# A change to a kernel

A Trainium2 kernel in Tile. Each change is traced through the code before it is run; then its result is given, and at the end why.

## The inputs

From the reference program:

~~~python
D_MODEL = 1024
BATCH = 1
SEQ = 256
DEPTH = 2
DEC_BATCH = 8
DEC_SEQ = 8
PAST_LEN = 2048
PAGE_SIZE = 128
MIX_W = D_MODEL
SSM_W = MIX_W // 2
SSM_P = 16
SSM_G = SSM_W // SSM_P
SSM_N = 64
ATTN_W = MIX_W - SSM_W
HEAD_DIM = 64
N_HEADS = ATTN_W // HEAD_DIM
N_KV = 2
GRP = N_HEADS // N_KV
KV_W = N_KV * HEAD_DIM
IN_W = SSM_W + ATTN_W + 2 * KV_W
WINDOW = 128
D_FF = 2816
PLE_DIM = 256
EPS = 1e-6
NEG_INF = -1e30
DT_MIN = 1e-3
DT_MAX = 1e-1
kernel_name = 'hymba_s5_swa_sink_macaron_step'
F32 = jnp.float32
_drawn_inputs = setup_inputs
def setup_inputs(seed: int = 0) -> dict:
    key = jax.random.key(seed)
    ks = iter(jax.random.split(key, 48))
    def nrm(shape, scale=1.0):
        return jax.random.normal(next(ks), shape, F32) * scale
    def gain(shape):
        return 1.0 + nrm(shape, 0.05)
    L = DEPTH
    inp = {}
    inp['x_prompt'] = nrm((BATCH, SEQ, D_MODEL))
    inp['x_sample'] = nrm((DEC_BATCH, DEC_SEQ, D_MODEL))
    inp['cache_k'] = nrm((L, DEC_BATCH, WINDOW, N_KV, HEAD_DIM))
    inp['cache_v'] = nrm((L, DEC_BATCH, WINDOW, N_KV, HEAD_DIM))
    inp['state_ssm_re'] = nrm((L, DEC_BATCH, SSM_G, SSM_N), 0.5)
    inp['state_ssm_im'] = nrm((L, DEC_BATCH, SSM_G, SSM_N), 0.5)
    inp['p_prompt'] = nrm((L, BATCH, SEQ, PLE_DIM))
    inp['p_sample'] = nrm((L, DEC_BATCH, DEC_SEQ, PLE_DIM))
    inp['ffn1_norm'] = gain((L, D_MODEL))
    inp['ffn1_w_gate'] = nrm((L, D_MODEL, D_FF), D_MODEL ** -0.5)
    inp['ffn1_w_up'] = nrm((L, D_MODEL, D_FF), D_MODEL ** -0.5)
    inp['ffn1_w_down'] = nrm((L, D_FF, D_MODEL), D_FF ** -0.5)
    inp['mix_norm'] = gain((L, D_MODEL))
    inp['w_in'] = nrm((L, D_MODEL, IN_W), D_MODEL ** -0.5)
    inp['ssm_lam_re'] = -0.5 + nrm((L, SSM_G, SSM_N), 0.01)
    inp['ssm_lam_im'] = jnp.pi * jnp.arange(SSM_N, dtype=F32) + nrm((L, SSM_G, SSM_N), 0.01)
    inp['ssm_log_dt'] = jax.random.uniform(next(ks), (L, SSM_G), F32, math.log(DT_MIN), math.log(DT_MAX))
    inp['ssm_b_re'] = nrm((L, SSM_G, SSM_N, SSM_P), (2 * SSM_P) ** -0.5)
    inp['ssm_b_im'] = nrm((L, SSM_G, SSM_N, SSM_P), (2 * SSM_P) ** -0.5)
    inp['ssm_c_re'] = nrm((L, SSM_G, SSM_P, SSM_N), (2 * SSM_N) ** -0.5)
    inp['ssm_c_im'] = nrm((L, SSM_G, SSM_P, SSM_N), (2 * SSM_N) ** -0.5)
    inp['ssm_d'] = nrm((L, SSM_W))
    inp['ssm_w_glu'] = nrm((L, SSM_W, SSM_W), SSM_W ** -0.5)
    inp['ssm_out_norm'] = gain((L, SSM_W))
    inp['attn_sinks'] = nrm((L, N_HEADS), 0.5)
    inp['attn_out_norm'] = gain((L, ATTN_W))
    inp['w_out'] = nrm((L, MIX_W, D_MODEL), MIX_W ** -0.5)
    inp['ffn2_norm'] = gain((L, D_MODEL))
    inp['ffn2_w_gate'] = nrm((L, D_MODEL, D_FF), D_MODEL ** -0.5)
    inp['ffn2_w_up'] = nrm((L, D_MODEL, D_FF), D_MODEL ** -0.5)
    inp['ffn2_w_down'] = nrm((L, D_FF, D_MODEL), D_FF ** -0.5)
    inp['ple_norm'] = gain((L, D_MODEL))
    inp['ple_w_gate'] = nrm((L, D_MODEL, D_MODEL), D_MODEL ** -0.5)
    inp['ple_w_proj'] = nrm((L, PLE_DIM, D_MODEL), PLE_DIM ** -0.5)
    inp['final_norm'] = gain((D_MODEL,))
    return inp
def setup_inputs(seed=0):
    import zlib
    import numpy as np
    out = dict(_drawn_inputs(seed))
    spreads = {}
    factors = {'ssm_lam_re': 17.569, 'attn_sinks': 3.283, 'ffn2_norm': 3.256, 'ple_norm': 32.742}
    for name, (base, spread) in spreads.items():
        noise = np.random.default_rng([zlib.crc32(name.encode()), seed]).standard_normal(out[name].shape)
        drawn = base * np.exp(spread * noise) if base else spread * noise
        out[name] = __import__('jax').numpy.asarray(drawn.astype(out[name].dtype))
    for name, factor in factors.items():
        out[name] = (out[name] * factor).astype(out[name].dtype)
    return out
~~~

## The kernel

This version passes the check below. Parts that the changes do not touch are left out, as marked.

~~~python
import math
from contextlib import ExitStack, nullcontext
import numpy as np
import concourse.bass as bass
import concourse.mybir as mybir
from concourse._compat import with_exitstack
from concourse.masks import make_identity
F32 = mybir.dt.float32
F32R = mybir.dt.float32r
AF = mybir.ActivationFunctionType
OP = mybir.AluOpType
AX = mybir.AxisListType
PSUM = bass.MemoryType.PSUM
DRAM = bass.MemoryType.DRAM
L = 2
P = 128
T = 320
TP = 256
D = 1024
KD = 8
FF = 22
HALVES = ((0, 12), (12, 22))
EPS = 1e-6
NC = 40
G = 32
NPRM = 44
SN = 107
STAT = (0, 107, 213)
PF = 2
WB = 4
MIXSEQ = 'w0 q0 p2 p3 u p8 e p9 v p4 i0 s0 p5 i1 r0 t0 s1 f0 x p6 i2 r1 w1 m0 f1 s2 p7 i3 r2 t1 m1 y0 f2 s3 z0 r3 y0 t2 m2 f3 z1 y0 w2 y1 m3 s4 z2 y1 f4 s5 y1 t3 w3 z3 m4 f5 y2 y2 z4 y2 y3 m5 y3 y3 a z5 z6 g0 g1 A0 n z7 A1 A2 S0 S1 S2 A3 S3'
ABUFS = {"s": 2, "p": 2, "qs": 1, "kc": 1, "vc": 1, "sx": 2, "pj": 1}
PBUFS = {"pa": 2, "pt": 3, "pc": 2, "po": 1}
KCUT = 7
NB = 32
NWARM = 14
LATER = 18
FAFTER = (5, 3, 4)
MAFTER = 2
PAFTER = 1
WTAG = ('pt', 'pt', 'pc', 'pc', 'po', 'pt', 'pc', 'pc')
@with_exitstack
def hybrid_step_kernel(ctx: ExitStack, tc, I, O):
    nc = tc.nc
    V, S, PE, PO = nc.vector, nc.scalar, nc.tensor, nc.gpsimd
    cpool = ctx.enter_context(tc.tile_pool(name="const", bufs=1))
    xpool = ctx.enter_context(tc.tile_pool(name="xres", bufs=1))
    wpool = ctx.enter_context(tc.tile_pool(name="wts", bufs=3))
    big = ctx.enter_context(tc.tile_pool(name="big", bufs=10))
    tab = ctx.enter_context(tc.tile_pool(name="tab", bufs=5))
    aux = ctx.enter_context(tc.tile_pool(name="aux", bufs=1))
    sm = ctx.enter_context(tc.tile_pool(name="small", bufs=1))
    pp_ = ctx.enter_context(tc.tile_pool(name="psum", bufs=1, space=PSUM))
    dram = ctx.enter_context(tc.tile_pool(name="scr", bufs=1, space=DRAM))
    uid = [0]
    def nm(s):
        uid[0] += 1
        return f"{s}_{uid[0]}"
    def bigt(shape, dt=F32):
        return big.tile(shape, dt, name=nm("big"), tag="big")
    def auxt(tag, shape):
        return aux.tile(shape, F32, name=nm(tag), tag=tag, bufs=ABUFS[tag])
    def pst(tag):
        return pp_.tile([P, 512], F32, name=nm(tag), tag=tag, bufs=PBUFS[tag])
    def pct():
        return pst("pc")[:, :T]
    def cp(out, in_):
        S.activation(out, in_, AF.Copy)
    xa = xpool.tile([P, 8, T], F32, name="xa")
    x = [xa[:, m, :] for m in range(8)]
    prm = cpool.tile([P, L * NPRM + 8], F32, name="prm")
    first = [wpool.tile([P, 1024], F32, name=nm("wr"), tag="wr", bufs=4) for _ in range(2)]
# ... lines 73 to 77 left out
        for raw, src in zip(first, firstw):
            headdma.append(nc.sync.dma_start(raw[:, 256 * q : 256 * q + 256],
                                             src[:, 256 * q : 256 * q + 256]).ins)
    zf = sm.tile([P, T], F32, name="zf", tag="ft", bufs=3)
    V.memset(zf, 0.0)
    zr_ = sm.tile([P, T], F32R, name="zr", tag="ft", bufs=3)
# ... lines 84 to 87 left out
    ident = cpool.tile([P, P], F32, name="ident")
    make_identity(nc, ident)
    ones = cpool.tile([P, 1], F32, name="ones")
    PO.memset(ones, 1.0)
    mhalf = cpool.tile([SN, 3], F32, name="mhalf")
    PO.memset(mhalf, -0.5)
    econ = cpool.tile([P, G], F32, name="econ")
    PO.memset(econ, math.e)
    maskp = cpool.tile([P, 384], F32, name="maskp")
    masks = cpool.tile([P, 384], F32, name="masks")
    sinkp = cpool.tile([P, L, 8], F32, name="sinkp")
    sinks = cpool.tile([P, L], F32, name="sinks")
    warm = cpool.tile([P, 1], F32, name="warm")
    S.activation(warm, ones, AF.Copy)
    GF1, GMIX, GF2, GPLE, GSSM, GATT, GDD = 0, 8, 16, 24, 32, 36, 40
    def gcol(l, off, m):
        c = l * NPRM + off + m
        return prm[:, c : c + 1]
# ... lines 106 to 135 left out
    lastdma = []
    def step(side):
        if side is not None:
            with tc.issue_after(lastwl[-1]), tc.issue_after(lastpool[-1]), tc.issue_after(lastdma[-1]):
                next(side, None)
    def wsplit(h, lo, raw, c):
        S.activation(h[:, c], raw[:, c], AF.Copy)
        lastwl.append(V.tensor_tensor(lo[:, c], raw[:, c], h[:, c].bitcast(F32),
                                      op=OP.subtract).ins)
    def wfetch():
        nxt = next(wsrc, None)
        if nxt is None:
            return
        src, n = nxt
        raw = wpool.tile([P, 1024], F32, name=nm("wr"), tag="wr", bufs=4)
        lastdma.append(nc.sync.dma_start(raw[:, :n], src).ins)
        h = wpool.tile([P, 1024], F32R, name=nm("wh"), tag="wh", bufs=WB)
        lo = wpool.tile([P, 1024], F32R, name=nm("wl"), tag="wl", bufs=WB)
        wsplit(h, lo, raw, slice(0, n))
        wready.append((h, lo))
    def wtake():
        while len(wready) < PF + 1:
            k = len(wready)
            wfetch()
            if len(wready) == k:
                break
        return wready.pop(0)
    waiting, held = [], []
    def mm3(ps, h, lo, off, pairs, start, stop):
        n = len(pairs)
        for k, (xh, xl) in enumerate(pairs):
            c = slice((off + k) * P, (off + k + 1) * P)
            with tc.issue_after(held[0]) if held else nullcontext():
                PE.matmul(ps, h[:, c], xh, start=start and k == 0, stop=False)
                PE.matmul(ps, h[:, c], xl, start=False, stop=False)
                mm = PE.matmul(ps, lo[:, c], xh, start=False, stop=stop and k == n - 1)
            if held:
                held[1] -= 3
# ... lines 174 to 180 left out
    class Norm:
        def __init__(self, nb, gain, split=True, pre=1.0):
            self.nb, self.gain, self.split, self.pre = nb, gain, split, pre
            self.acc = None
            self.sums = []
            self.h, self.l = [], []
        def add(self, m, src):
            if self.split:
                self.cut(m, src)
            self.stat(src, last=not self.split and m == self.nb - 1)
        def stat(self, src, mul=None, add=None, last=False):
            first = self.acc is None
            if first:
                self.acc = sm.tile([P, T], F32, name=nm("acc"), tag="acc", bufs=2)
            sq = self.acc if first else sm.tile([P, T], F32, name=nm("sq"), tag="sq", bufs=2)
            if mul is None:
                S.activation(sq, src, AF.Square, scale=self.pre)
            else:
                mul.tensor_tensor(sq, src, src, op=OP.mult)
            if last:
                self.sums.append(sq)
            elif not first:
                (add or V).tensor_tensor(self.acc, self.acc, sq, op=OP.add)
        def cut(self, m, src, scaled=None):
            if m % 4 == 0:
                self.h.append(bigt([P, 4, T], F32R))
                self.l.append(bigt([P, 4, T], F32R))
            h, lo = self.h[m // 4][:, m % 4, :], self.l[m // 4][:, m % 4, :]
            g = self.gain(m)
            if scaled is None:
                S.activation(h, src, AF.Copy, scale=g)
                V.scalar_tensor_tensor(lo, src, g, h.bitcast(F32), op0=OP.mult, op1=OP.subtract)
            else:
                V.scalar_tensor_tensor(src, src, g, scaled, op0=OP.mult, op1=OP.mult)
                S.activation(h, src, AF.Copy)
                V.tensor_tensor(lo, src, h.bitcast(F32), op=OP.subtract)
        def pairs(self):
            return [
                (self.h[m // 4][:, m % 4, :], self.l[m // 4][:, m % 4, :])
                for m in range(self.nb)
            ]
        def finish(self, then=None, hold=0):
            ps = pst("pa")
            for c, t0 in enumerate(STAT):
                sums = [self.acc] + self.sums
                for i, a in enumerate(sums):
                    mm = PE.matmul(ps[:SN, c : c + 1], a[:, t0 : t0 + SN], ones, start=i == 0,
                              stop=i == len(sums) - 1)
            ms = sm.tile([SN, 3], F32, name=nm("ms"), tag="ms", bufs=2)
            V.tensor_scalar(ms, ps[:SN, :3], 1.0 / (self.nb * P), EPS, op0=OP.mult, op1=OP.add)
            r4 = sm.tile([SN, 3], F32, name=nm("r4"), tag="r4", bufs=2)
            lastpool.append(PO.tensor_tensor(r4, ms, mhalf, op=OP.pow).ins)
            if then is None:
                return self.spread(r4)
            def later():
                pr = self.spread(r4)
                r = sm.tile([P, T], F32, name=nm("r"), tag="r", bufs=2)
                if self.pre == 1.0:
                    V.tensor_copy(r, pr)
                else:
                    V.tensor_scalar(r, pr, self.pre, None, op0=OP.mult)
                then(r)
            waiting.append([hold or LATER, later])
            if hold:
                held[:] = [mm.ins, hold]
        def spread(self, r4):
            pr = pst("pa")
            for c, t0 in enumerate(STAT):
                PE.transpose(pr[:, t0 : t0 + SN], r4[:, c : c + 1].to_broadcast([SN, P]),
                             ident[:SN, :SN])
            return pr[:, :T]
    def ffn(l, idx, pre, post, side=None, after=3, head=False):
# ... lines 253 to 255 left out
        def got(v):
            nonlocal r
            r = v
        if after < 5:
            S.activation(warm, pre.acc[:, 0:1], AF.Silu)
        for hi_, (m0, m1) in enumerate(HALVES):
            at = []
            def act(m, pg, pu):
                t = sm.tile([P, T], F32, name=nm("ft"), tag="ft", bufs=3)
                V.tensor_tensor(t, pg, r, op=OP.mult)
                S.activation(t, t, AF.Silu)
                a = sm.tile([P, T], F32, name=nm("fa"), tag="fa", bufs=2)
                V.tensor_tensor(a, pu, t, op=OP.mult)
                if (m - m0) % 2 == 0:
                    at.append(bigt([P, 2, 2, T], F32R))
                h, lo = at[-1][:, m % 2, 0, :], at[-1][:, m % 2, 1, :]
                S.activation(h, a, AF.Copy)
                V.tensor_tensor(lo, a, h.bitcast(F32), op=OP.subtract)
                step(side)
# ... lines 275 to 307 left out
            for mo in range(8):
# ... lines 309 to 313 left out
                t = sm.tile([P, T], F32, name=nm("fd"), tag="ft", bufs=3)
# ... lines 315 to 319 left out
    wb_d = [dram.tile([4, P, 1024], F32, name=f"wbd{l}") for l in range(L)]
    wc_d = [dram.tile([4, P, 1024], F32, name=f"wcd{l}") for l in range(L)]
    kt_d = [dram.tile([512, 240], F32, name=f"ktd{l}") for l in range(L)]
    tt_d = [dram.tile([P, 4096], F32, name=f"ttd{l}") for l in range(L)]
    gtab = []
    TWO_PI = 2.0 * math.pi
# ... lines 326 to 328 left out
    MAGIC = 12582912.0
    def st(name, shape=(P, G), bufs=1):
        return sm.tile(list(shape), F32, name=nm(name), tag=name, bufs=bufs)
    def cmul(orr, oi, ar, ai, br, bi, shape):
        t1 = st("cm1", (P, 4, G))
        t2 = st("cm2", (P, 4, G))
        n = shape[1]
        V.tensor_tensor(t1[:, :n], ar, br, op=OP.mult)
        V.tensor_tensor(t2[:, :n], ai, bi, op=OP.mult)
        V.tensor_tensor(orr, t1[:, :n], t2[:, :n], op=OP.subtract)
        t3 = st("cm3", (P, 4, G))
        t4 = st("cm4", (P, 4, G))
        V.tensor_tensor(t3[:, :n], ar, bi, op=OP.mult)
        V.tensor_tensor(t4[:, :n], ai, br, op=OP.mult)
        V.tensor_tensor(oi, t3[:, :n], t4[:, :n], op=OP.add)
    def powers(pr, pi):
        PO.memset(pr[:, 0, :], 1.0)
        PO.memset(pi[:, 0, :], 0.0)
        for m in (1, 2, 4):
            shp = [P, m, G]
            cmul(pr[:, m + 1 : 2 * m + 1, :], pi[:, m + 1 : 2 * m + 1, :],
                 pr[:, m : m + 1, :].to_broadcast(shp), pi[:, m : m + 1, :].to_broadcast(shp),
                 pr[:, 1 : m + 1, :], pi[:, 1 : m + 1, :], shp)
    def prep(l):
        yield
        lam = st("lam", (P, 3, G))
        nc.sync.dma_start(lam, I["lam"][l])
        lr, li, ld = lam[:, 0], lam[:, 1], lam[:, 2]
        bt = auxt("kc", [P, 2, G, 16])
        nc.sync.dma_start(bt, I["bt"][l])
        ct = auxt("vc", [P, 2, G, 16])
        nc.sync.dma_start(ct, I["ct"][l])
        pr, pi = st("pwr", (P, 9, G)), st("pwi", (P, 9, G))
        dt = st("dt")
        PO.tensor_tensor(dt, econ, ld, op=OP.pow)
        zr, zi = st("zr"), st("zi")
        PO.tensor_tensor(zr, lr, dt, op=OP.mult)
        PO.tensor_tensor(zi, li, dt, op=OP.mult)
        er = st("er")
        PO.tensor_tensor(er, econ, zr, op=OP.pow)
        yield
        if l == 0:
            zt = auxt("sx", [P, 4, 112])
# ... lines 372 to 385 left out
        V.tensor_scalar(zi, zi, 0.5, None, op0=OP.mult)
        h2 = st("h2")
        V.tensor_tensor(h2, zi, zi, op=OP.mult)
# ... lines 389 to 393 left out
        V.scalar_tensor_tensor(sn, sn, 1.0, zi, op0=OP.add, op1=OP.mult)
# ... lines 395 to 397 left out
        V.tensor_scalar(cs, cs, 1.0, None, op0=OP.add)
        t = st("pt")
        V.tensor_tensor(t, sn, sn, op=OP.mult)
# ... lines 401 to 404 left out
        V.scalar_tensor_tensor(us, sn, 2.0, cs, op0=OP.mult, op1=OP.mult)
# ... lines 406 to 425 left out
        V.tensor_tensor(t, uc, uc, op=OP.mult)
        V.tensor_tensor(er, us, us, op=OP.mult)
        V.tensor_tensor(t, t, er, op=OP.add)
# ... lines 429 to 450 left out
        am = st("am")
        V.tensor_scalar(am, pr[:, 1, :], -1.0, None, op0=OP.add)
        den, d2 = st("den"), st("d2")
        V.tensor_tensor(den, lr, lr, op=OP.mult)
        V.tensor_tensor(d2, li, li, op=OP.mult)
        V.tensor_tensor(den, den, d2, op=OP.add)
        V.reciprocal(den, den)
        qr, qi, q2 = st("qr"), st("qi"), st("q2")
        V.tensor_tensor(qr, am, lr, op=OP.mult)
        V.tensor_tensor(q2, pi[:, 1, :], li, op=OP.mult)
        V.tensor_tensor(qr, qr, q2, op=OP.add)
        V.tensor_tensor(qr, qr, den, op=OP.mult)
        V.tensor_tensor(qi, pi[:, 1, :], lr, op=OP.mult)
        V.tensor_tensor(q2, am, li, op=OP.mult)
        V.tensor_tensor(qi, qi, q2, op=OP.subtract)
        V.tensor_tensor(qi, qi, den, op=OP.mult)
        shb = [P, G, 16]
        bb = auxt("sx", [P, 2, G, 16])
        tb = auxt("s", [P, G, 16])
        qrb, qib = qr.unsqueeze(2).to_broadcast(shb), qi.unsqueeze(2).to_broadcast(shb)
        V.tensor_tensor(bb[:, 0], bt[:, 0], qrb, op=OP.mult)
        V.tensor_tensor(tb, bt[:, 1], qib, op=OP.mult)
        V.tensor_tensor(bb[:, 0], bb[:, 0], tb, op=OP.subtract)
        V.tensor_tensor(bb[:, 1], bt[:, 1], qrb, op=OP.mult)
        V.tensor_tensor(tb, bt[:, 0], qib, op=OP.mult)
        V.tensor_tensor(bb[:, 1], bb[:, 1], tb, op=OP.add)
        qb = auxt("sx", [P, 1088])
        bst = qb[:, 0:512].rearrange("p (g c) -> p g c", c=16)
        V.tensor_copy(bst[0:64], bb[0:64, 0])
        V.tensor_copy(bst[64:128], bb[64:128, 1])
        yield
        q = qb[:, 512:1088].rearrange("p (t k g) -> p t k g", t=2, k=9)
        prr, pir = st("prr", (P, 8, G)), st("pir", (P, 8, G))
        for k in range(8):
            cp(prr[:, 7 - k], pr[:, k])
            cp(pir[:, 7 - k], pi[:, k])
        V.tensor_copy(q[0:64, 0, 0:8], prr[0:64])
        V.tensor_copy(q[64:128, 0, 0:8], pir[64:128])
        V.tensor_scalar(q[0:64, 1, 0:8], pir[0:64], -1.0, None, op0=OP.mult)
        V.tensor_copy(q[64:128, 1, 0:8], prr[64:128])
        yield
        for gb in range(4):
            es = []
            for hf in range(2):
                gs = slice(gb * 8 + hf * 4, gb * 8 + hf * 4 + 4)
                e = auxt("s", [P, 4, 8, 16])
                e2 = auxt("p", [P, 4, 8, 16])
                sh = [P, 4, 8, 16]
                for i, o in ((0, e), (1, e2)):
                    V.tensor_tensor(
                        o,
                        q[:, i, 0:8, gs].rearrange("p k g -> p g k").unsqueeze(3).to_broadcast(sh),
                        bb[:, i, gs, :].unsqueeze(2).to_broadcast(sh), op=OP.mult)
                V.tensor_tensor(e, e, e2, op=OP.add)
                es.append(e)
            yield
            for hf in range(2):
                wst = auxt("p", [P, 4, P])
                pw = pst("pa")
                for g in range(4):
                    PE.transpose(pw[:, g * P : (g + 1) * P],
                                 es[hf][:, g].rearrange("p k q -> p (k q)"), ident)
                cp(wst, pw.rearrange("p (g c) -> p g c", g=4))
                nc.sync.dma_start(wb_d[l][gb][:, hf * 512 : hf * 512 + 512],
                                  wst.rearrange("p g c -> p (g c)"))
            yield
        qc = q
        V.tensor_copy(qc[0:64, 0], pr[0:64])
        V.tensor_scalar(qc[64:128, 0], pi[64:128], -1.0, None, op0=OP.mult)
        V.tensor_scalar(qc[0:64, 1], pi[0:64], -1.0, None, op0=OP.mult)
        V.tensor_scalar(qc[64:128, 1], pr[64:128], -1.0, None, op0=OP.mult)
        ktd = kt_d[l][:, 112:].rearrange("(p b q j) c -> j b p q c", b=2, q=4, j=4)
        pk = None
        for gb in range(4):
            cas = []
            for hf in range(2):
                gs = slice(gb * 8 + hf * 4, gb * 8 + hf * 4 + 4)
                ca = auxt("s", [P, 4, 9, 16])
                c2 = auxt("p", [P, 4, 9, 16])
                sh = [P, 4, 9, 16]
                for i, o in ((0, ca), (1, c2)):
                    V.tensor_tensor(
# ... lines 533 to 551 left out
            if gb % 2 == 1:
                if gb == 1:
                    kt2 = auxt("kc", [P, 2, 512])
                kt = kt2[:, gb // 2]
                cp(kt, pk)
                for j in range(4):
                    p0 = j * 32 + (j % 2) * 16
                    nc.sync.dma_start(ktd[j, gb // 2],
                                      kt[p0 : p0 + 16].rearrange("p (q c) -> p q c", c=P))
            yield
        src = kt_d[l].rearrange("(p g) c -> p g c", g=G)
        for i in range(8):
            dst = tt_d[l][i * 16 : i * 16 + 16, :].rearrange("p (g c) -> p g c", c=P)
            PO.dma_start(dst, src[:, :, (7 - i) * 16 : (7 - i) * 16 + P])
            if i % 4 == 3:
                yield
    def mix(l, pre, post):
        xs = pre.pairs()
        rr = []
        pend = []
        groups = [0]
        tabs = {}
        ud = dram.tile([4 * P, 8, NC], F32, name=f"ud{l}")
        def load(kind, gb):
            t = tabs[kind, gb] = tab.tile([P, 8, P], F32, name=nm(kind), tag="tab")
            src = {"wb": wb_d[l][gb], "wc": wc_d[l][gb], "tt": tt_d[l][:, gb * 1024 : (gb + 1) * 1024]}
            nc.sync.dma_start(t.rearrange("p g c -> p (g c)"), src[kind])
        for gb in range(4):
            load("wb", gb)
        u2 = bigt([P, 4, 8, NC])
        U = bigt([P, G, NC])
        Vt = bigt([P, G, NC])
        qT = bigt([P, 4, T])
        kv = []
        def proj(m):
            h, lo = wtake()
            ps = pct() if m in (0, 1, 4, 5, 6, 7) else pst("pt")[:, :T]
            mm3(ps, h, lo, 0, xs, True, True)
            pend.append((m, ps))
            groups[0] += 1
            if groups[0] == MAFTER:
                pre.finish(rr.append)
            drain()
        def proj2(m):
            w = [wtake(), wtake()]
            ps = [pct(), pct()]
            for k0, k1 in ((0, KCUT), (KCUT, 8)):
                for p, (wh, wl) in zip(ps, w):
                    mm3(p, wh, wl, k0, xs[k0:k1], k0 == 0, k1 == 8)
            pend.extend(((m, ps[0]), (m + 1, ps[1])))
            groups[0] += 2
            if groups[0] == MAFTER:
                pre.finish(rr.append)
            drain()
        def drain(need=None):
            if need is not None and not rr and any(m == need for m, _ in pend):
                waiting.pop(0)[1]()
            while rr and pend:
                evac(*pend.pop(0))
        def evac(m, ps):
            r = rr[0]
            if m < 4:
                V.tensor_tensor(u2[:, m].rearrange("p j c -> p c j"),
                                ps.rearrange("p (c j) -> p c j", j=8),
                                r.rearrange("p (c j) -> p c j", j=8), op=OP.mult)
            elif m < 8:
                V.tensor_tensor(qT[:, m - 4, :], ps, r, op=OP.mult)
            else:
                t = sm.tile([P, T], F32, name=nm("kv"), tag=f"kv{m}", bufs=1)
                V.tensor_tensor(t, ps, r, op=OP.mult)
                PO.dma_start(O["kvT"][l, m - 8], t)
                kv.append(t)
        behind = []
        def shuffle(k):
            for gb in range(4):
                drain(gb)
                nc.sync.dma_start(ud[gb * P : gb * P + P], u2[:, gb])
            src = ud.rearrange("(g p) j c -> j p g c", p=16)
            for j in range(8):
                nc.sync.dma_start(U[j * 16 : j * 16 + 16], src[j])
        def chunk_in(gb):
            pv = pst("pa")
            for g in range(8):
                for e in range(0, P, 64):
                    mm = PE.matmul(pv[e : e + 64, g * NC : (g + 1) * NC],
                                   tabs["wb", gb][:, g, e : e + 64], U[:, gb * 8 + g, :],
                                   start=True, stop=True)
            behind[:] = [mm.ins]
            cp(Vt[:, gb * 8 : gb * 8 + 8, :], pv[:, : 8 * NC].rearrange("p (g c) -> p g c", g=8))
        gr, gi, ect, est, dec = gtab[l]
        H = bigt([P, G, NC])
        fin = st("fin", (P, G, 9))
        h0 = st("h0", (P, G, 8))
        nc.sync.dma_start(h0, I["h0"][l])
        PO.memset(H[:, :, 0:1], 0.0)
        S.activation(H[:, :, NB:NC], h0, AF.Copy)
        def rotate(gb):
            gs = slice(gb * 8, gb * 8 + 8)
            v = Vt[:, gs, 0:NB]
            c, z = ect[:, gs], est[:, gs]
            tg = auxt("s", [P, 3, 8, NB])
            t, w, g = tg[:, 0], tg[:, 1], tg[:, 2]
            def turn(src):
                V.tensor_tensor(t, src, c, op=OP.mult)
                V.tensor_tensor(w[0:64], src[64:128], z[64:128], op=OP.mult)
                V.tensor_tensor(w[64:128], src[0:64], z[0:64], op=OP.mult)
            turn(v)
            V.tensor_tensor(t, t, w, op=OP.subtract)
            V.tensor_tensor_scan(g.rearrange("p g c -> p (g c)"),
                                 dec[:, gs].rearrange("p g c -> p (g c)"),
                                 t.rearrange("p g c -> p (g c)"), 0.0, OP.mult, OP.add)
            turn(g)
            V.tensor_tensor(H[:, gs, 1:NB], t[:, :, 0 : NB - 1], w[:, :, 0 : NB - 1], op=OP.add)
            V.tensor_tensor(fin[:, gs, 8:9], t[:, :, NB - 1 : NB], w[:, :, NB - 1 : NB], op=OP.add)
        kct = auxt("kc", [P, 8, P])
        nc.sync.dma_start(kct, I["kc"][l])
        vct = auxt("vc", [P, 8, P])
        nc.sync.dma_start(vct, I["vc"][l])
        ya = bigt([P, 4, T])
        vtok = sm.tile([P, 3, P], F32, name=nm("vtok"), tag="vtok", bufs=1)
        qs = auxt("qs", [P, 8, 2, 32])
        hold = {}
        def attn_setup():
            kT, vT = kv
            hold["kT"] = kT
            pv = pst("pt")
            for c, t0 in enumerate((0, P, T - P)):
                PE.transpose(pv[:, c * P : (c + 1) * P], vT[:, t0 : t0 + P], ident)
            cp(vtok, pv[:, : 3 * P].rearrange("p (c d) -> p c d", c=3))
            PO.memset(qs, 0.0)
        def sample_q():
            for kvh in range(2):
                pz = slice(kvh * 64, kvh * 64 + 64)
                cp(qs[pz, :, kvh, :].rearrange("p b (m i) -> p m b i", m=4),
                   qT[pz, :, TP:T].rearrange("p m (b i) -> p m b i", i=8))
        class Prompt:
            def __init__(self, m):
                self.m = m
            def scores(self):
                m, kT = self.m, hold["kT"]
                s = self.s = auxt("s", [P, 2, 386])
                PO.tensor_copy(s[:, :, 0:386:385],
                               sinkp[:, l, 2 * m : 2 * m + 2].unsqueeze(2).to_broadcast([P, 2, 2]))
                for k in range(2):
                    pz = slice(k * 64, k * 64 + 64)
                    ps = pst("pt")
                    PE.matmul(ps[:, 0:256], qT[pz, m, P : 2 * P], kT[pz, 0:256],
                              start=True, stop=True)
                    PE.matmul(ps[:, 256:384], qT[pz, m, 0:P], kT[pz, 0:P], start=True, stop=True)
                    V.scalar_tensor_tensor(s[:, k, 1:385], ps[:, 0:384], 0.125, maskp,
                                           op0=OP.mult, op1=OP.add)
                mneg = sm.tile([P, 2, 2], F32, name=nm("mneg"), tag="mneg", bufs=2)
                dn = sm.tile([P, 2, 2, 2], F32, name=nm("dn"), tag="dn", bufs=2)
# ... lines 705 to 713 left out
            def flip(self):
                pt = self.pt = auxt("p", [P, 6, P])
                for n in (1, 0):
                    pp = pst("pt")
                    for kb in range(n + 1):
                        for k in range(2):
                            c = kb * 2 + k
                            r0 = (1 if n else 257) + kb * P
                            PE.transpose(pp[:, c * P : (c + 1) * P], self.s[:, k, r0 : r0 + P], ident)
                    w = 2 * (n + 1)
                    cp(pt[:, 2 * n : 2 * n + w], pp[:, : w * P].rearrange("p (c q) -> p c q", c=w))
            def mix(self):
                po = pst("po")
                for n in (1, 0):
                    for kb in range(n + 1):
                        for k in range(2):
                            PE.matmul(po[k * 64 : k * 64 + 64, n * P : (n + 1) * P],
                                      vtok[:, kb, k * 64 : k * 64 + 64],
                                      self.pt[:, 2 * n + kb * 2 + k, :], start=kb == 0, stop=kb == n)
                cp(ya[:, self.m, 0:TP], po[:, 0:TP])
        class Sample:
            def __init__(self, tp):
                self.tp = tp
            def scores(self):
                tp = self.tp
                if tp == 0:
                    sample_q()
                ps = pst("pt")[:, :384].rearrange("p (t c) -> p t c", t=2)
                for t in range(2):
                    for bl in range(2):
                        b = 4 * tp + 2 * t + bl
                        PE.matmul(ps[bl * 64 : bl * 64 + 64, t, 0:P],
                                  qs[:, b].rearrange("p k c -> p (k c)"), kct[:, b, :],
                                  start=True, stop=True)
                for t in range(2):
                    b = 4 * tp + 2 * t
                    PE.matmul(ps[:, t, P:192], qs[:, b : b + 2].rearrange("p b k c -> p (b k c)"),
                              hold["kT"][:, TP:T], start=True, stop=True)
                s = self.s = sm.tile([P, 2, 193], F32, name=nm("ss"), tag="ss", bufs=2)
# ... lines 753 to 761 left out
                mneg = sm.tile([P, 2], F32, name=nm("sneg"), tag="sneg", bufs=2)
                V.tensor_reduce(mneg, s, axis=AX.X, op=OP.max, negate=True)
                dn = sm.tile([P, 2, 2], F32, name=nm("sdn"), tag="sdn", bufs=2)
# ... lines 765 to 770 left out
            def flip(self):
                pp = pst("pt")
                for t in range(2):
                    PE.transpose(pp[:, t * P : (t + 1) * P], self.s[:, t, 0:P], ident)
                for t in range(2):
                    PE.transpose(pp[:, (2 + t) * P : (3 + t) * P], self.s[:, t, 64:192], ident)
                pt = self.pt = auxt("p", [P, 4, P])
                cp(pt, pp.rearrange("p (t c) -> p t c", t=4))
            def mix(self):
                tp = self.tp
                if tp == 0:
                    hold["pos"] = pst("po")
                pos = hold["pos"][:, :256].rearrange("p (b c) -> p b c", b=8)
                pt = self.pt.rearrange("p (h b) (l k c) -> p h k (b l) c", h=2, l=2, k=2)
                for k in range(2):
                    PE.matmul(pos[k * 64 : k * 64 + 64, 4 * tp : 4 * tp + 4, :],
                              vtok[64:, 2, k * 64 : k * 64 + 64], pt[64:, 1, k],
                              start=True, stop=False)
                for b in range(4):
                    for k in range(2):
                        PE.matmul(pos[k * 64 : k * 64 + 64, 4 * tp + b, :],
                                  vct[:, 4 * tp + b, k * 64 : k * 64 + 64], pt[:, 0, k, b],
                                  start=False, stop=b == 3)
                if tp == 1:
                    cp(ya[:, :, TP:T].rearrange("p m (b i) -> p b m i", i=8),
                       pos.rearrange("p b (m i) -> p b m i", m=4))
        yg = bigt([P, 4, T])
        ygh, ygl = bigt([P, 4, T], F32R), bigt([P, 4, T], F32R)
        def chunk_out(gb):
            tt_, wc_ = tabs["tt", gb], tabs["wc", gb]
            yx = auxt("sx", [NC, 8, 8, 16])
            py = pst("pa")
            for g2 in range(4):
                for src, w, first in ((U, tt_, True), (H, wc_, False)):
                    for e in range(2):
                        g8 = g2 * 2 + e
                        PE.matmul(py[e * 64 : e * 64 + NC, g2 * P : (g2 + 1) * P],
                                  src[:, gb * 8 + g8, :], w[:, g8, :],
                                  start=first, stop=not first)
                if g2 == 1:
                    yield
            for e in range(2):
                cp(yx[:, :, e::2, :].rearrange("c j g p -> c g j p"),
                   py[e * 64 : e * 64 + NC].rearrange("c (g j p) -> c g j p", g=4, j=8))
            yield
            po = pst("pa")
            for j in range(8):
                PE.transpose(po[:, j * NC : (j + 1) * NC],
                             yx[:, j].rearrange("c g p -> c (g p)"), ident[:NC, :NC])
            V.scalar_tensor_tensor(yg[:, gb, :].rearrange("p (c j) -> p j c", j=8),
                                   u2[:, gb], gcol(l, GDD, gb),
                                   po[:, :T].rearrange("p (j c) -> p j c", j=8),
                                   op0=OP.mult, op1=OP.add)
            t = sm.tile([P, T], F32, name=nm("ge"), tag="ft", bufs=3)
            S.activation(t, yg[:, gb, :], AF.Square, scale=math.sqrt(0.044715))
            V.scalar_tensor_tensor(t, t, 1.0, yg[:, gb, :], op0=OP.add, op1=OP.mult)
            S.activation(t, t, AF.Tanh, scale=math.sqrt(2.0 / math.pi))
            V.scalar_tensor_tensor(yg[:, gb, :], t, 1.0, yg[:, gb, :], op0=OP.add, op1=OP.mult)
            S.activation(ygh[:, gb, :], yg[:, gb, :], AF.Copy)
            V.tensor_tensor(ygl[:, gb, :], yg[:, gb, :], ygh[:, gb, :].bitcast(F32),
                            op=OP.subtract)
            yield
        ns = Norm(4, lambda m: gcol(l, GSSM, m), pre=0.25)
        na = Norm(4, lambda m: gcol(l, GATT, m))
        ygp = [(ygh[:, k, :], ygl[:, k, :]) for k in range(4)]
        def glu(mp):
            h, lo = wtake()
            for mm in range(2):
                m = mp * 2 + mm
                ps = pct()
                mm3(ps, h, lo, mm * 4, ygp, True, True)
                t = sm.tile([P, T], F32, name=nm("gs"), tag="ft", bufs=3)
                S.activation(t, ps, AF.Tanh, scale=0.25)
                V.scalar_tensor_tensor(yg[:, m, :], t, 1.0, yg[:, m, :], op0=OP.add, op1=OP.mult)
                ns.stat(yg[:, m, :])
        acc = {}
        def wout(n, mp):
            h, lo = wtake()
            for mm in range(2):
                mo = mp * 2 + mm
                nrm = ns if n == "wos" else na
                first = mo not in acc
                if first:
                    acc[mo] = pst(WTAG[mo])[:, :T]
                mm3(acc[mo], h, lo, mm * 4, nrm.pairs(), first, not first)
                if not first:
                    V.tensor_tensor(x[mo], x[mo], acc[mo], op=OP.add)
                    post(mo)
        def attn_norm():
            for m in range(4):
                na.stat(ya[:, m, :])
            na.finish(lambda ra: [na.cut(m, ya[:, m, :], ra) for m in range(4)], 12)
        def ssm_norm():
            ns.finish(lambda rs: [ns.cut(m, yg[:, m, :], rs) for m in range(4)], 12)
        un = [Prompt(m) for m in range(4)] + [Sample(0), Sample(1)]
        co = [chunk_out(gb) for gb in range(4)]
        ops = {
            "p": proj, "q": proj2, "i": chunk_in, "u": shuffle, "r": rotate,
            "v": lambda k: attn_setup(), "s": lambda k: un[k].scores(),
            "f": lambda k: un[k].flip(), "m": lambda k: un[k].mix(),
            "y": lambda k: next(co[k], None), "g": glu,
            "a": lambda k: attn_norm(), "n": lambda k: ssm_norm(),
            "x": lambda k: ple_load(l), "z": ple_proj,
            "t": lambda k: load("tt", k), "w": lambda k: load("wc", k),
            "e": lambda k: S.activation(warm, rr[0][:, 0:1], AF.Exp),
            "A": lambda k: wout("woa", k), "S": lambda k: wout("wos", k),
        }
        for o in seq:
            with tc.issue_after(behind[0]) if behind and o[0] in "pzg" else nullcontext():
                ops[o[0]](int(o[1:] or 0))
        shp = [P, G, 8]
        ft = auxt("s", [P, 2, G, 8])
        V.tensor_tensor(ft[:, 0], h0, gr.unsqueeze(2).to_broadcast(shp), op=OP.mult)
        for a, b in ((0, 64), (64, 0)):
            V.tensor_tensor(ft[a : a + 64, 1], h0[b : b + 64],
                            gi[b : b + 64].unsqueeze(2).to_broadcast([64, G, 8]), op=OP.mult)
        V.tensor_tensor(ft[:, 0], ft[:, 0], Vt[:, :, NB:NC], op=OP.add)
        V.tensor_tensor(fin[:, :, 0:8], ft[:, 0], ft[:, 1], op=OP.add)
        PO.dma_start(O["hf"][l], fin)
        PO.dma_start(O["kcs"][l], kct[:, :, 8:P])
        PO.dma_start(O["vcs"][l], vct[8:P])
    pj_now = {}
    def ple_load(l):
        pj = pj_now["pj"] = auxt("pj", [P, 8, T])
        praw = pj[:, 6:8]
        nc.sync.dma_start(praw, I["pT"][l])
        pp = bigt([P, 2, 2, T], F32R)
        for k in range(2):
            S.activation(pp[:, k, 0, :], praw[:, k, :], AF.Copy)
            V.tensor_tensor(pp[:, k, 1, :], praw[:, k, :], pp[:, k, 0, :].bitcast(F32),
                            op=OP.subtract)
        pj_now["pairs"] = [(pp[:, k, 0, :], pp[:, k, 1, :]) for k in range(2)]
    def ple_proj(m):
        if m % 4 == 0:
            pj_now["w"] = wtake()
        ps = pct()
        mm3(ps, *pj_now["w"], (m % 4) * 2, pj_now["pairs"], True, True)
        cp(pj_now["pj"][:, m, :], ps)
    def ple(l, pre, post):
        xs = pre.pairs()
        r = None
        def got(v):
            nonlocal r
            r = v
# ... lines 915 to 917 left out
        def gate(m, pg):
            t = sm.tile([P, T], F32, name=nm("pg"), tag="ft", bufs=3)
            V.tensor_tensor(t, pg, r, op=OP.mult)
            S.activation(t, t, AF.Sigmoid)
            V.tensor_tensor(t, pj[:, m, :], t, op=OP.mult)
            V.tensor_tensor(x[m], x[m], t, op=OP.add)
            post(m)
# ... lines 925 to 934 left out
    for raw in first:
        next(wsrc)
        wready.append((wpool.tile([P, 1024], F32R, name=nm("wh"), tag="wh", bufs=WB),
                       wpool.tile([P, 1024], F32R, name=nm("wl"), tag="wl", bufs=WB)))
# ... lines 939 to 967 left out
        S.activation(x[m], x[m], AF.Copy, scale=gf)
    r = pre.finish()
    for i, (m0, m1) in enumerate(((0, 1), (1, 3), (3, 6), (6, 8))):
# ... lines 971 to 973 left out
def _blocks(w, mper, kper=None):
    n, k, m = w.shape
    a = w.reshape(n, k // P, P, m // (P * mper), mper, P)
    a = a.transpose(0, 3, 2, 4, 1, 5)
    return a.reshape(n, m // (P * mper), P, mper * (k // P) * P)
def _cols(v):
    n, f = v.shape
    return v.reshape(n, f // P, P).transpose(2, 0, 1)
def _layout(inp):
    np_ = {k: np.asarray(v) for k, v in inp.items()}
    A = {}
# ... lines 985 to 1038 left out
_OUTS = {
# ... lines 1040 to 1045 left out
def _build(arrays):
    import concourse.bacc as _bacc
    import concourse.tile as _tile
    nc = _bacc.Bacc("TRN2", target_bir_lowering=False, num_devices=1,
                     dynamic_dma_scratch_size=4096)
    I = {
        n: nc.dram_tensor(n, a.shape, mybir.dt.from_np(a.dtype), kind="ExternalInput").ap()
        for n, a in arrays.items()
    }
    O = {n: nc.dram_tensor("o_" + n, s, F32, kind="ExternalOutput").ap() for n, s in _OUTS.items()}
    with _tile.TileContext(nc) as tc:
        hybrid_step_kernel(tc, I, O)
    return nc
# ... lines 1059 to 1069 left out
    hf = R["hf"].reshape(L, 2, 64, G, 9)
# ... lines 1071 to 1074 left out
def kernel(**inputs):
    from concourse.bass_utils import run_bass_kernel_spmd as _run
    arrays = _layout(inputs)
    nc = _build(arrays)
    r = _run(nc, [arrays], core_ids=[0])
    return _unlayout({n: np.asarray(r.results[0]["o_" + n]) for n in _OUTS})
~~~

## The check

Each version is built for the chip and then run in the instruction-level simulator with its race detector on. The run must end, and the outputs must be finite and agree with the reference within bounds. A version can fail by a data race, a semaphore race, a deadlock, NaN or inf, wrong values, a read of memory that it has not written, or a refusal by the build. The simulator fills memory that was never written with NaN and refuses most reads of bytes that still belong to an earlier tile. Tile gives a tile its slot at its first write; tiles of one tag take their slots in the order in which the code first writes them, while other ready work may be reordered; a deadlock over slots is found when the kernel is built. The race detector takes semaphore waits and drains, with what follows from them, as order. Queue order serves between TensorE's matmuls and transposes, except in the row-tile case below; on another engine it does not order a compute instruction's write after an earlier compute instruction's read, whatever the distance. It also counts as data races, when nothing orders them, two engines on one PSUM bank and 32-partition quadrant, reads included; two matmuls from different row tiles of one tiling mode into one bank and quadrant; and two Pool instructions in which different Q7 cores both read or both write the same 16 partitions, the cores being counted from each operand's start partition. A wait on an engine's compute instruction covers its earlier compute instructions. Most reads of SBUF or PSUM bytes last written under another tensor's name are refused, padding included.

## Change 1, to the kernel above

~~~diff
--- before.py
+++ after.py
@@ -28,7 +28,7 @@
 STAT = (0, 107, 213)
 PF = 2
 WB = 4
-MIXSEQ = 'w0 q0 p2 p3 u p8 e p9 v p4 i0 s0 p5 i1 r0 t0 s1 f0 x p6 i2 r1 w1 m0 f1 s2 p7 i3 r2 t1 m1 y0 f2 s3 z0 r3 y0 t2 m2 f3 z1 y0 w2 y1 m3 s4 z2 y1 f4 s5 y1 t3 w3 z3 m4 f5 y2 y2 z4 y2 y3 m5 y3 y3 a z5 z6 g0 g1 A0 n z7 A1 A2 S0 S1 S2 A3 S3'
+MIXSEQ = 'w0 q0 p2 p3 u p8 e p9 v p4 s0 p5 f0 p6 i0 t0 r0 i1 w1 r1 i2 t1 r2 s1 i3 w2 r3 x p7 m0 f1 y0 s2 y0 m1 s3 f2 t2 y1 w3 m2 f3 y1 m3 s4 z0 t3 y2 z1 f4 y2 z2 s5 z3 y3 f5 y2 y1 y0 m4 z4 y3 y3 z5 z6 m5 a g0 g1 A0 n z7 A1 A2 S0 S1 S2 A3 S3'
 ABUFS = {"s": 2, "p": 2, "qs": 1, "kc": 1, "vc": 1, "sx": 2, "pj": 1}
 PBUFS = {"pa": 2, "pt": 3, "pc": 2, "po": 1}
 KCUT = 7
@@ -153,6 +153,9 @@
         lo = wpool.tile([P, 1024], F32R, name=nm("wl"), tag="wl", bufs=WB)
         wsplit(h, lo, raw, slice(0, n))
         wready.append((h, lo))
+    def later_load(out, src):
+        with tc.issue_after(lastdma[-1]):
+            nc.sync.dma_start(out, src)
     def wtake():
         while len(wready) < PF + 1:
             k = len(wready)
@@ -351,6 +354,8 @@
                  pr[:, 1 : m + 1, :], pi[:, 1 : m + 1, :], shp)
     def prep(l):
         yield
+        if l == 0:
+            yield
         lam = st("lam", (P, 3, G))
         nc.sync.dma_start(lam, I["lam"][l])
         lr, li, ld = lam[:, 0], lam[:, 1], lam[:, 2]
@@ -465,6 +470,7 @@
         V.tensor_tensor(qi, qi, q2, op=OP.subtract)
         V.tensor_tensor(qi, qi, den, op=OP.mult)
         shb = [P, G, 16]
+        yield
         bb = auxt("sx", [P, 2, G, 16])
         tb = auxt("s", [P, G, 16])
         qrb, qib = qr.unsqueeze(2).to_broadcast(shb), qi.unsqueeze(2).to_broadcast(shb)
@@ -480,40 +486,6 @@
         V.tensor_copy(bst[64:128], bb[64:128, 1])
         yield
         q = qb[:, 512:1088].rearrange("p (t k g) -> p t k g", t=2, k=9)
-        prr, pir = st("prr", (P, 8, G)), st("pir", (P, 8, G))
-        for k in range(8):
-            cp(prr[:, 7 - k], pr[:, k])
-            cp(pir[:, 7 - k], pi[:, k])
-        V.tensor_copy(q[0:64, 0, 0:8], prr[0:64])
-        V.tensor_copy(q[64:128, 0, 0:8], pir[64:128])
-        V.tensor_scalar(q[0:64, 1, 0:8], pir[0:64], -1.0, None, op0=OP.mult)
-        V.tensor_copy(q[64:128, 1, 0:8], prr[64:128])
-        yield
-        for gb in range(4):
-            es = []
-            for hf in range(2):
-                gs = slice(gb * 8 + hf * 4, gb * 8 + hf * 4 + 4)
-                e = auxt("s", [P, 4, 8, 16])
-                e2 = auxt("p", [P, 4, 8, 16])
-                sh = [P, 4, 8, 16]
-                for i, o in ((0, e), (1, e2)):
-                    V.tensor_tensor(
-                        o,
-                        q[:, i, 0:8, gs].rearrange("p k g -> p g k").unsqueeze(3).to_broadcast(sh),
-                        bb[:, i, gs, :].unsqueeze(2).to_broadcast(sh), op=OP.mult)
-                V.tensor_tensor(e, e, e2, op=OP.add)
-                es.append(e)
-            yield
-            for hf in range(2):
-                wst = auxt("p", [P, 4, P])
-                pw = pst("pa")
-                for g in range(4):
-                    PE.transpose(pw[:, g * P : (g + 1) * P],
-                                 es[hf][:, g].rearrange("p k q -> p (k q)"), ident)
-                cp(wst, pw.rearrange("p (g c) -> p g c", g=4))
-                nc.sync.dma_start(wb_d[l][gb][:, hf * 512 : hf * 512 + 512],
-                                  wst.rearrange("p g c -> p (g c)"))
-            yield
         qc = q
         V.tensor_copy(qc[0:64, 0], pr[0:64])
         V.tensor_scalar(qc[64:128, 0], pi[64:128], -1.0, None, op0=OP.mult)
@@ -565,6 +537,40 @@
             PO.dma_start(dst, src[:, :, (7 - i) * 16 : (7 - i) * 16 + P])
             if i % 4 == 3:
                 yield
+        prr, pir = st("prr", (P, 8, G)), st("pir", (P, 8, G))
+        for k in range(8):
+            cp(prr[:, 7 - k], pr[:, k])
+            cp(pir[:, 7 - k], pi[:, k])
+        V.tensor_copy(q[0:64, 0, 0:8], prr[0:64])
+        V.tensor_copy(q[64:128, 0, 0:8], pir[64:128])
+        V.tensor_scalar(q[0:64, 1, 0:8], pir[0:64], -1.0, None, op0=OP.mult)
+        V.tensor_copy(q[64:128, 1, 0:8], prr[64:128])
+        yield
+        for gb in range(4):
+            es = []
+            for hf in range(2):
+                gs = slice(gb * 8 + hf * 4, gb * 8 + hf * 4 + 4)
+                e = auxt("s", [P, 4, 8, 16])
+                e2 = auxt("p", [P, 4, 8, 16])
+                sh = [P, 4, 8, 16]
+                for i, o in ((0, e), (1, e2)):
+                    V.tensor_tensor(
+                        o,
+                        q[:, i, 0:8, gs].rearrange("p k g -> p g k").unsqueeze(3).to_broadcast(sh),
+                        bb[:, i, gs, :].unsqueeze(2).to_broadcast(sh), op=OP.mult)
+                V.tensor_tensor(e, e, e2, op=OP.add)
+                es.append(e)
+            yield
+            for hf in range(2):
+                wst = auxt("p", [P, 4, P])
+                pw = pst("pa")
+                for g in range(4):
+                    PE.transpose(pw[:, g * P : (g + 1) * P],
+                                 es[hf][:, g].rearrange("p k q -> p (k q)"), ident)
+                cp(wst, pw.rearrange("p (g c) -> p g c", g=4))
+                nc.sync.dma_start(wb_d[l][gb][:, hf * 512 : hf * 512 + 512],
+                                  wst.rearrange("p g c -> p (g c)"))
+            yield
     def mix(l, pre, post):
         xs = pre.pairs()
         rr = []
@@ -625,10 +631,10 @@
         def shuffle(k):
             for gb in range(4):
                 drain(gb)
-                nc.sync.dma_start(ud[gb * P : gb * P + P], u2[:, gb])
+                PO.dma_start(ud[gb * P : gb * P + P], u2[:, gb])
             src = ud.rearrange("(g p) j c -> j p g c", p=16)
             for j in range(8):
-                nc.sync.dma_start(U[j * 16 : j * 16 + 16], src[j])
+                PO.dma_start(U[j * 16 : j * 16 + 16], src[j])
         def chunk_in(gb):
             pv = pst("pa")
             for g in range(8):
@@ -642,7 +648,7 @@
         H = bigt([P, G, NC])
         fin = st("fin", (P, G, 9))
         h0 = st("h0", (P, G, 8))
-        nc.sync.dma_start(h0, I["h0"][l])
+        later_load(h0, I["h0"][l])
         PO.memset(H[:, :, 0:1], 0.0)
         S.activation(H[:, :, NB:NC], h0, AF.Copy)
         def rotate(gb):
@@ -670,6 +676,7 @@
         ya = bigt([P, 4, T])
         vtok = sm.tile([P, 3, P], F32, name=nm("vtok"), tag="vtok", bufs=1)
         qs = auxt("qs", [P, 8, 2, 32])
+        na = Norm(4, lambda m: gcol(l, GATT, m))
         hold = {}
         def attn_setup():
             kT, vT = kv
@@ -684,6 +691,22 @@
                 pz = slice(kvh * 64, kvh * 64 + 64)
                 cp(qs[pz, :, kvh, :].rearrange("p b (m i) -> p m b i", m=4),
                    qT[pz, :, TP:T].rearrange("p m (b i) -> p m b i", i=8))
+        def attn_stat(m):
+            if na.acc is None:
+                na.acc = sm.tile([P, T], F32, name=nm("acc"), tag="acc", bufs=2)
+                hold["acc"] = True
+            else:
+                hold["acc"] = False
+            if m is not None:
+                sq = na.acc if hold["acc"] else sm.tile([P, T], F32, name=nm("sq"), tag="sq", bufs=2)
+                S.activation(sq[:, 0:TP], ya[:, m, 0:TP], AF.Square)
+                if not hold["acc"]:
+                    V.tensor_tensor(na.acc[:, 0:TP], na.acc[:, 0:TP], sq[:, 0:TP], op=OP.add)
+                return
+            sq = sm.tile([P, 4, 64], F32, name=nm("sq"), tag="sq", bufs=2)
+            S.activation(sq, ya[:, :, TP:T], AF.Square)
+            V.tensor_tensor(sq[:, 0:2], sq[:, 0:2], sq[:, 2:4], op=OP.add)
+            V.tensor_tensor(na.acc[:, TP:T], sq[:, 0], sq[:, 1], op=OP.add)
         class Prompt:
             def __init__(self, m):
                 self.m = m
@@ -731,6 +754,7 @@
                                       vtok[:, kb, k * 64 : k * 64 + 64],
                                       self.pt[:, 2 * n + kb * 2 + k, :], start=kb == 0, stop=kb == n)
                 cp(ya[:, self.m, 0:TP], po[:, 0:TP])
+                attn_stat(self.m)
         class Sample:
             def __init__(self, tp):
                 self.tp = tp
@@ -794,6 +818,7 @@
                 if tp == 1:
                     cp(ya[:, :, TP:T].rearrange("p m (b i) -> p b m i", i=8),
                        pos.rearrange("p b (m i) -> p b m i", m=4))
+                    attn_stat(None)
         yg = bigt([P, 4, T])
         ygh, ygl = bigt([P, 4, T], F32R), bigt([P, 4, T], F32R)
         def chunk_out(gb):
@@ -831,7 +856,6 @@
                             op=OP.subtract)
             yield
         ns = Norm(4, lambda m: gcol(l, GSSM, m), pre=0.25)
-        na = Norm(4, lambda m: gcol(l, GATT, m))
         ygp = [(ygh[:, k, :], ygl[:, k, :]) for k in range(4)]
         def glu(mp):
             h, lo = wtake()
@@ -857,11 +881,9 @@
                     V.tensor_tensor(x[mo], x[mo], acc[mo], op=OP.add)
                     post(mo)
         def attn_norm():
-            for m in range(4):
-                na.stat(ya[:, m, :])
-            na.finish(lambda ra: [na.cut(m, ya[:, m, :], ra) for m in range(4)], 12)
+            na.finish(lambda ra: [na.cut(m, ya[:, m, :], ra) for m in range(4)])
         def ssm_norm():
-            ns.finish(lambda rs: [ns.cut(m, yg[:, m, :], rs) for m in range(4)], 12)
+            ns.finish(lambda rs: [ns.cut(m, yg[:, m, :], rs) for m in range(4)])
         un = [Prompt(m) for m in range(4)] + [Sample(0), Sample(1)]
         co = [chunk_out(gb) for gb in range(4)]
         ops = {
@@ -893,7 +915,7 @@
     def ple_load(l):
         pj = pj_now["pj"] = auxt("pj", [P, 8, T])
         praw = pj[:, 6:8]
-        nc.sync.dma_start(praw, I["pT"][l])
+        later_load(praw, I["pT"][l])
         pp = bigt([P, 2, 2, T], F32R)
         for k in range(2):
             S.activation(pp[:, k, 0, :], praw[:, k, :], AF.Copy)
~~~

### Trace

**Step 1. Inventory, in diff order.**
- `MIXSEQ`: new order of mixer operations. It touches tags `tab`, `s`, `p`, `sx`, and PSUM `pa`, `pt`, `pc`, `po`.
- `later_load`: a sync-queue DMA issued under `tc.issue_after(lastdma[-1])`.
- `prep`: an extra `yield` for `l == 0`, another before `bb`; the `prr`/`pir`/`wb_d` block moves behind the `kt_d`/`tt_d` block.
- `shuffle`: 12 DMAs move from `nc.sync` to `PO`.
- `h0` and `praw` loads go through `later_load`.
- `na` is created earlier; `attn_stat` accumulates squares per unit in tags `acc`, `sq`.
- `attn_norm` and `ssm_norm` drop the hold of 12, so `LATER` = 18 applies.

**Step 2. `MIXSEQ`, the table loads.** Tag `tab` has 5 slots. Four `wb` plus `w0` fill them.
- `t0` follows `i0`, `w1` follows `i1`, `t1` follows `i2`, `w2` follows `i3`; each takes a `wb` slot whose last reader is already written.
- Live then: wc0, tt0, wc1, tt1, wc2. `t2` and `w3` come after the second `y0`, which ends the reads of tt0 and wc0.
- `t3` comes after the second `y1`, which ends tt1 and wc1.

Every load has a freed slot behind it in code order, so tag `tab` closes.

**Step 3. `MIXSEQ`, attention units.** `s0` follows `p4`, `s1` follows `p5`, `s2` follows `p6`, `s3` follows `p7`, so each `qT` block is written. Tag `s` has 2 slots: `s0` is consumed at `f0` before `r0`, `r1`, `r2`; `s1` stays live over `r3` (one more slot) and ends at `f1`; `s2` and `s3` together make two, then `f2`, `f3`. Tag `p` holds at most two flipped tiles (f0 to m0, f1 to m1, f2 to m2). These orders close.

**Step 4. `MIXSEQ`, the `y` operations.** `chunk_out` has three yields, so three trips per `gb`:
- trip 1: `py = pst("pa")`, matmuls for g2 = 0, 1;
- trip 2: g2 = 2, 3, then `cp(yx[...], py[...])`, the first write of `yx` (tag `sx`) and the last read of `py`;
- trip 3: `po = pst("pa")`, eight transposes reading `yx`.

The new order, `y` tokens only: y0 y0, y1 y1, y2 y2, y3, y2, y1, y0, y3 y3. Each number occurs three times, so all the work is written. The old order finished y0 before starting y1, and so on, with at most one `yx` live.

**Step 5. How many `yx` tiles are live?** `ABUFS` gives `"sx": 2`, unchanged.
- Second `y0`: yx0 takes one slot; its readers are in the third `y0`.
- Second `y1`: yx1 takes the other; its readers are in the third `y1`.
- Second `y2`: yx2 needs a slot. Both tiles ahead of it still have readers, written later in the code.

Could the scheduler run the third trip of y0 or y1 early and free a slot? Those transposes need a `po` tile from tag `pa`, `PBUFS` 2. First writes in tag `pa` go in code order: py0, py1, py2, py3, po2, po1, po0, po3.

**Step 6. Following the cycle through `pa`.**
- py0 and py1 are evacuated into yx0 and yx1, so both `pa` slots become free.
- py2 takes one. Its last reader is the copy into yx2, which waits for an `sx` slot.
- py3 (first trip of `y3`) takes the other. Its matmuls can run: tt3 and wc3 are requested before it. Its readers are the copies into yx3, which is behind yx2 in tag `sx`.
- po2 is next in `pa`; no slot is free, and its transposes read yx2 besides.
- po1 and po0, whose transposes would free yx1 and yx0, stand behind po2.

So yx2 waits for yx0 or yx1, these wait for po0 or po1, these wait for a `pa` slot, and the slots are held by py2 and py3, which wait for yx2 and yx3. Even without the rule between po2 and po1, py2 and py3 occupy both slots. No other reader of yx0 or yx1 exists, and no other operation between `y2` and the third `y0` frees a `pa` tile: `z` uses `pc`, `s` and `f` use `pt`, `m` uses `po`. The cycle stands. The definition of `seq` is left out; `MIXSEQ` is the only printed string with these tokens.

**Step 7. `prep` move.** Does `q` lose values? `qc = q` is written, read by the `ca`/`c2` products, then `q[..., 0:8]` is written again from `prr`/`pir`; both come from `pr`, `pi`, which no printed line alters after the powers. `bb` must survive longer; bb and qb fill both `sx` slots, and the partly left-out `ca` loop shows no `sx` tile. `kt2` reuses `kc` after `bt`'s last read. The count of `step` calls against yields (now two more for l = 0) rests on left-out `ffn` lines and stays undecided.

**Step 8. `shuffle` on `PO`, and `later_load`.** The DRAM tile `ud` is written by four DMAs and read by eight. The Trainium skill's page on DMA says that one queue does not order two DMAs and a completion wait is needed; Tile records the dependency through tile `ud` and emits the waits, whatever the issuing engine. `h0` and `praw` keep their destinations and readers, and `lastdma` gets its first printed entry from `wfetch`, with head entries in left-out lines.

**Step 9. `attn_stat`.** m0 is the first unit: `na.acc[:, 0:TP]` is written by Square. m1, m2, m3 add into it. m5 writes `na.acc[:, TP:T]` from `sq[:, 0]` and `sq[:, 1]` after the fold of `sq[:, 2:4]`; 4 × 64 columns are all written by the Square. All 320 columns exist before `a`. Tag `acc` holds na and ns at once, 2 slots. The values match the old sum up to rounding order.

**Step 10. Hold change.** The `cut` of `na` must run before `A0` calls `nrm.pairs()`. Between `a` and `A0`, `g0` and `g1` give 4 × 4 pairs, 48 matmuls against 18 if `waiting` counts as `held` does; the countdown is left out.

**Step 11. Weighing.** Steps 7 and 10 leave only undecided left-out lines. Step 6 gives a closed cycle over `sx` and `pa` that no schedule avoids, since first writes in a tag keep code order. The forecast is a slot deadlock, found when the kernel is built, in the first layer's mixer.

Verdict before the run: it deadlocks (chance of passing: 4 in 100).

### Result

The version deadlocked.

~~~text
DeadlockException: Deadlock detected!
Tile sx_649_3778 (needed by I-3811, InstActivation from kernel.py::68) is waiting for a slot of tag 'sx' of pool 'aux' (bufs=2); all of that tag's slots are held by sx_612_3601, sx_630_3687.
Tile wh_697_4071 (needed by I-4073, InstActivation from kernel.py::142) is waiting for a slot of tag 'wh' of pool 'wts' (bufs=4); all of that tag's slots are held by wh_604_3550, wh_645_3764, wh_672_3928, wh_684_4008.
Tile wr_728_4245 (needed by I-4246, InstDMACopy from kernel.py::151) is waiting for a slot of tag 'wr' of pool 'wts' (bufs=4); all of that tag's slots are held by wr_696_4069, wr_705_4113, wr_714_4161, wr_723_4213.
If the tiles on a line above must be live at the same time, raise bufs= for their tag or give some of them another tag.
  line 1100, in kernel: nc = _build(arrays)
  line 1078, in _build: with _tile.TileContext(nc) as tc:
~~~

## Trying a fix

Steps 5 and 6 found it: sx_649_3778 is yx2, and the holders sx_612_3601 and sx_630_3687 are yx0 and yx1, whose third trips `MIXSEQ` puts behind `y2 y2 y3 y2`. The wh and wr lines are likely blocked weight prefetch behind it. The token order must change.

~~~diff
--- before.py
+++ after.py
@@ -29,5 +29,5 @@
 PF = 2
 WB = 4
-MIXSEQ = 'w0 q0 p2 p3 u p8 e p9 v p4 s0 p5 f0 p6 i0 t0 r0 i1 w1 r1 i2 t1 r2 s1 i3 w2 r3 x p7 m0 f1 y0 s2 y0 m1 s3 f2 t2 y1 w3 m2 f3 y1 m3 s4 z0 t3 y2 z1 f4 y2 z2 s5 z3 y3 f5 y2 y1 y0 m4 z4 y3 y3 z5 z6 m5 a g0 g1 A0 n z7 A1 A2 S0 S1 S2 A3 S3'
+MIXSEQ = 'w0 q0 p2 p3 u p8 e p9 v p4 s0 p5 f0 p6 i0 t0 r0 i1 w1 r1 i2 t1 r2 s1 i3 w2 r3 x p7 m0 f1 y0 s2 y0 m1 s3 f2 t2 y1 w3 m2 f3 y1 m3 s4 z0 t3 y0 z1 f4 y1 z2 s5 z3 y2 f5 y2 y2 y3 m4 z4 y3 y3 z5 z6 m5 a g0 g1 A0 n z7 A1 A2 S0 S1 S2 A3 S3'
 ABUFS = {"s": 2, "p": 2, "qs": 1, "kc": 1, "vc": 1, "sx": 2, "pj": 1}
 PBUFS = {"pa": 2, "pt": 3, "pc": 2, "po": 1}
~~~

The y order becomes y0 y0 y1 y1 y0 y1 y2 y2 y2 y3 y3 y3: two `yx` live at most, and the `pa` order py0, py1, po0, po1, py2 onward always has a freed slot. `yg`, `ygh`, `ygl` are written earlier in tag `big`; with u2, U, Vt, H, pp and ya they make 9 of its 10, qT having ended at `s4` and the pre-norm tiles at `p7`. Left-out lines of `prep` and `ffn` could still hide a fault; passing is likely. Chance of passing: 82 in 100.

The patched version passed the check.

The run confirms that the new token order builds and passes; the patched version was not run on a chip. It cures the fault: at most two `yx` tiles are live in code order. It gives up the overlap of block 2 with block 3, and that of the third trips of blocks 0 and 1 with blocks 2 and 3, while blocks 0 and 1 still interleave with each other. The count of 9 in tag `big` is consistent with the pass but was not tested alone. No other printed place shows the slip.

## Why change 1 failed

The deciding rule is the check's: tiles of one tag are first written in code order. With it, a slot is freed only after its tile's last use, here its last reader. Before the change, `MIXSEQ` ran the three trips of each block before the next block began, so each `yx` was read before the next was written, and no `pa` tile of a later block stood in front of its reader.

On a chip. The build stops while the instructions are being ordered, so no program exists and nothing reaches a chip.

The trace in hindsight. The forecast was right. Steps 5 and 6 decided it: the `sx` half matches the message, while the `pa` half stays an inference, since no `pa` tile is listed. One false step: step 9, "Tag `acc` holds na and ns at once". The last read of `na.acc` is in `na.finish`, written at `a`, and `ns.acc` is first written at `g0` after it, so code order does not need both live. The patched version keeps the changed `prep`, `shuffle`, `attn_stat` and hold, so the open doubts of steps 7 and 10, which rested on left-out lines, did not fail this check there.

To carry over. When an operation string is reordered so that generator stages interleave, count the tiles live between the stage that writes and the stage that reads them against `bufs`. Then check whether the releasing stage needs a tile of another tag whose earlier first writes are themselves blocked.
